# A change to a kernel

A Trainium2 kernel in Tile. Each change is traced through the code before it is run; then its result is given, and at the end why.

## The inputs

From the reference program:

~~~python
D_MODEL = 1024
BATCH = 1
SEQ = 256
DEPTH = 2
HEAD_DIM = 64
ROT_DIM = HEAD_DIM // 4
ROPE_THETA = 500000.0
DIL_GROUPS = ((128, 1), (512, 4), (2048, 16))
HEADS_PER_DIL_GROUP = 2
N_HEADS_A = len(DIL_GROUPS) * HEADS_PER_DIL_GROUP
N_HEADS_B = 6
N_HEADS_M = 4
MOBA_BLOCK = 256
MOBA_TOPK = 3
MOBA_Q_CHUNK = 32
N_MEM = 256
D_FF = 4 * D_MODEL
N_BRANCH = 3
WIDTH_A = N_HEADS_A * HEAD_DIM
WIDTH_A_OUT = HEADS_PER_DIL_GROUP * HEAD_DIM
WIDTH_B = N_HEADS_B * HEAD_DIM
WIDTH_M = N_HEADS_M * HEAD_DIM
D_IN = 3 * WIDTH_A + 3 * WIDTH_B + WIDTH_M + N_BRANCH * D_MODEL
RMS_EPS = 1e-6
NEG_INF = -1e30
DEPTH_2 = 1
GRID_W = 64
CTX_LEN = 256
MLA_HEADS = 8
QK_NOPE = 128
QK_ROPE = 64
V_DIM = 128
Q_LORA = 384
KV_LORA = 256
ROPE_BASE = 10000.0
ROPE_PAIRS = QK_ROPE // 4
Q_BLOCK = 128
ATTN_SCALE = (QK_NOPE + QK_ROPE) ** -0.5
MLA_WIDTH = MLA_HEADS * V_DIM
ML_HEADS = 4
ML_INNER = 1024
ML_HEAD_DIM = ML_INNER // ML_HEADS
QKV_BLOCK = 4
QKV_NBLK = ML_INNER // QKV_BLOCK
def setup_inputs(seed=0):
    out = dict(first_inputs(seed))
    for name, value in second_inputs(seed + 1).items():
        if name != "x":
            out[name + "_2"] = value
    return out
def setup_inputs(seed=0):
    import zlib
    import numpy as np
    out = dict(_drawn_inputs(seed))
    spreads = {}
    factors = {'norm_mix': 2.823,
     'norm_mem': 8.0,
     'ctx_2': 3.395,
     'b_mod_2': 3.679,
     'norm1_2': 8.0,
     'q_norm_2': 8.0,
     'w_uq_2': 3.277,
     'kv_norm_2': 8.0,
     'conv_b_2': 8.0,
     'w_gate_2': 2.681,
     'ml_norm_2': 47.966,
     'ml_skip_2': 8.0,
     'norm2_2': 8.0,
     'final_norm_2': 7.953}
    for name, (base, spread) in spreads.items():
        noise = np.random.default_rng([zlib.crc32(name.encode()), seed]).standard_normal(out[name].shape)
        drawn = base * np.exp(spread * noise) if base else spread * noise
        out[name] = jnp.asarray(drawn.astype(out[name].dtype))
    for name, factor in factors.items():
        out[name] = (out[name] * factor).astype(out[name].dtype)
    return out
~~~

## The kernel

This version passes the check below. Parts that the changes do not touch are left out, as marked.

~~~python
from contextlib import ExitStack
import numpy as np
import concourse.bass as bass
import concourse.tile as tile
from concourse import mybir
from concourse._compat import with_exitstack
FT = mybir.dt.float32
FR = mybir.dt.float32r
AF = mybir.ActivationFunctionType
OP = mybir.AluOpType
AX = mybir.AxisListType
PSUM = bass.MemoryType.PSUM
NEG = -1e30
EPS = 1e-6
PIECE = 512
WR = 4
WH = 4
FA = 3.0
FM = 2.0
PTB = 1
PTL = 1
CV = (None, None, 0, 1, 2, 3, None, None)
BD = 4
# ... lines 24 to 29 stand in the diff
HQ = 20
LP = (2, 1, 2)
E1 = 3
NP = (2, 6)
NL = 3
MS = 2
LAST = (4, 2, 1, 1)
HP = 40
# ... lines 38 to 48 left out
def shape_constants():
# ... lines 50 to 53 left out
    def add(name, a):
# ... lines 55 to 58 left out
        parts.append(a)
# ... lines 60 to 76 left out
    add("ones", np.ones((P, P)))
# ... lines 78 to 88 left out
    split.append(n)
# ... lines 90 to 99 left out
def vec_layout():
    sizes = [("g_mix", 16), ("g_mem", 16), ("g_mlp", 16), ("g_fin", 8), ("c", 8), ("cc", 8), ("b_mod", 48),
# ... lines 102 to 111 left out
def lay_out(i):
# ... lines 113 to 117 left out
    o["xT"] = act_t(g["x"][0])
# ... lines 119 to 140 left out
    o["w_up"] = np.stack([pair_tiles(g["w_up"][l]) for l in range(2)])
# ... lines 142 to 161 left out
class Filler:
    def __init__(self):
        self.q = []
    def add(self, gen):
        self.q.append(gen)
        return gen
    def fill(self, us):
        while us > 0 and self.q:
            try:
                us -= next(self.q[0]) or 0.0
            except StopIteration:
                self.q.pop(0)
    def need(self, gen):
        while gen in self.q:
            try:
                next(self.q[0])
            except StopIteration:
                self.q.pop(0)
def in_turn(*gens):
    gens = list(gens)
    while gens:
        g = gens.pop(0)
        for c in g:
            yield c
            if c is None:
                gens.append(g)
                break
def drain(gen):
    for _ in gen:
        pass
@with_exitstack
def fused_kernel(ctx: ExitStack, tc: tile.TileContext, I, out):
    nc = tc.nc
    V, A, G, PE = nc.vector, nc.scalar, nc.gpsimd, nc.tensor
# ... lines 196 to 198 left out
    per = ctx.enter_context(tc.tile_pool(name="per", bufs=1))
# ... lines 200 to 207 left out
    nc_all = I["consts"].shape[1]
# ... lines 209 to 212 left out
    xT = per.tile([128, 8, 256], FT, name="xT")
# ... lines 214 to 220 left out
    b1p = b1.enter_context(tc.tile_pool(name="b1p", bufs=1, side="right"))
    mbuf = b1p.tile([128, nc_all - csplit[1]], FT, name="mbuf")
# ... lines 223 to 227 left out
    def vc(n, j=0, w=1):
        o = vcols[n][0] + j
        return vbuf[:, o:o + w]
    ident = cv("ident")
    ones = cv("ones")
    def mm(o, l, r, st, sp):
        PE.matmul(o, l, r, start=st, stop=sp, skip_group_check=True)
# ... lines 235 to 239 left out
    def fl_tile(nm):
        return flp.tile([128, 512], FT, tag="fl", name=nm)
    def wk_tile(nm):
        return wk.tile([128, 1024], FT, tag="wk", name=nm)
    def pair(o):
        return o.rearrange("p (m n) -> p m n", m=2)
    def both(row):
        return row[:, None, :].to_broadcast([128, 2, 256])
    def load_w(src, parts=1):
        K, n = src.shape[1], src.shape[2]
        t = wrp.tile([128, 2048], FT, tag="wr", name="wr")
        v = t[:, :K * n].rearrange("p (k n) -> p k n", k=K)
        for a in range(0, K, K // parts):
# ... lines 253 to 258 stand in the diff
    def pieces(v, small=0):
        K, n = v.shape[1], v.shape[2]
        step = max(1, PIECE // n)
        for k0 in [*range(small), *range(small, K, step)]:
            k1 = k0 + 1 if k0 < small else min(K, k0 + step)
            for n0 in range(0, n, PIECE):
                n1 = min(n, n0 + PIECE)
                src = v[:, k0:k1, n0:n1]
                p0 = np_[0] % WH * PIECE
                np_[0] += 1
# ... lines 269 to 275 stand in the diff
                        share[1] -= 1
                        G.tensor_tensor(lv, src, hv.bitcast(FT), op=OP.subtract)
                    else:
                        V.tensor_tensor(lv, src, hv.bitcast(FT), op=OP.subtract)
                yield k0, k1, n0, hv, lv
    def three(o, wh, wl, xh, xl, st, sp):
        mm(o, wh, xh, st, False)
        mm(o, wh, xl, False, False)
        mm(o, wl, xh, False, sp)
    def w_stationary(v, xs, o, small=0, ks=0, first=True, last=True):
        xh, xl = xs
        K, n = v.shape[1], v.shape[2]
        for k0, k1, _, hv, lv in pieces(v, small):
            for k in range(k0, k1):
                for m in range(n // 128):
                    ms = slice(m * 128, (m + 1) * 128)
                    three(o[:, m * 256:(m + 1) * 256], hv[:, k - k0, ms], lv[:, k - k0, ms], xh[:, ks + k],
                          xl[:, ks + k], first and k == 0 and m == 0, last and k == K - 1)
                yield 0.33 * (n // 128)
    def x_stationary(v, xs, os_, ks=None, first=True, last=True):
        xh, xl = xs
        K, n = v.shape[1], v.shape[2]
        koff = ks or 0
        for k0, k1, _, hv, lv in pieces(v):
            for k in range(k0, k1):
                for t in range(2):
                    ts_ = slice(t * 128, (t + 1) * 128)
                    kk = k + koff
                    st, sp = first and k == 0, last and k == K - 1
# ... lines 305 to 312 left out
    def out_banks():
        dw = [wk_tile(f"dn{j}") for j in range(2)]
        return [dw[j // 2][:, (j % 2) * 512:(j % 2) * 512 + 512] for j in range(4)]
    def accumulate(w, dn, xh, xl, kx, first, last):
        def one(k, m, hv, lv, m0, kk):
            ms = slice((m - m0) * 128, (m - m0 + 1) * 128)
            three(dn[m // 2][:, (m % 2) * 256:(m % 2) * 256 + 256], hv[:, kk, ms], lv[:, kk, ms], xh[:, kx + k],
                  xl[:, kx + k], first and k == 0 and m % 2 == 0, last and k == 1)
        if last:
            for q in range(4):
                for k0, k1, _, hv, lv in pieces(w[:, :, q * 256:(q + 1) * 256]):
                    for m in (2 * q, 2 * q + 1):
                        for k in range(k0, k1):
                            one(k, m, hv, lv, 2 * q, k - k0)
        else:
            for k0, k1, n0, hv, lv in pieces(w):
# ... lines 329 to 341 stand in the diff
            A.copy(d[a, :, i], u[a])
            V.tensor_tensor(d[b, :, i], u[a], d[a, :, i].bitcast(FT), op=OP.subtract)
    def square_sum(xv, K, ssum, tp):
        for k in range(K):
            if k == 0:
                A.square(ssum, xv[:, 0])
            else:
                t = tp.tile([128, 256], FT, tag="sq", name="sq", bufs=2)
                A.square(t, xv[:, k])
                G.tensor_tensor(ssum, ssum, t, op=OP.add)
    def rstd_cols(ssum, n, nm, bank=None):
        ps = (bank or acc_tile)("ps_" + nm)
        halves = [ssum] if len(ssum.shape) == 2 else [ssum[:, i] for i in range(ssum.shape[1])]
        for t in range(2):
            for i, v in enumerate(halves):
                mm(ps[:, t:t + 1], v[:, t * 128:(t + 1) * 128], ones[:, 0:1], t + i == 0, i == len(halves) - 1)
        r = sm.tile([128, 2], FT, tag="rc_" + nm, name="rc_" + nm, bufs=2)
        with tc.high_priority(offset=HR):
            V.tensor_scalar(r, ps[:, 0:2], 1.0 / n, EPS, op0=OP.mult, op1=OP.add)
            G.tensor_tensor(r, r, mhalf[:, 0:2], op=OP.pow)
        return r
    def bcast_rows(col2, dst, bank=None):
        ps = (bank or acc_tile)("ps_bc")
        for t in range(2):
# ... lines 366 to 387 stand in the diff
    kml = [b1p.tile([128, 2, 256], FR, name=f"kml{l}") for l in range(2)]
    vm = [b1p.tile([128, 2, 256], FT, name=f"vm{l}") for l in range(2)]
    l0 = ExitStack()
    lp0 = l0.enter_context(tc.tile_pool(name="lp0", bufs=1, reuse_waits="tile"))
    with tc.tile_pool(name="memp", bufs=1) as mp:
        memT = mp.tile([128, 8, 256], FT, name="memT")
        nc.scalar.dma_start(out=vbuf[:, :nv0], in_=I["vecs"][:, :nv0])
        wkm = wrp.tile([128, 2048], FT, tag="wr", name="wr").rearrange("p (k n) -> p k n", k=8)
        for a, b in ((0, 1), (1, 2), (2, 4), (4, 6), (6, 8)):
            nc.sync.dma_start(out=memT[:, a:b], in_=I["memT"][:, a:b])
            nc.sync.dma_start(out=wkm[:, a:b], in_=I["w_mkv"][0, 0][:, a:b])
        wvm = load_w(I["w_mkv"][0, 1], LP[0])
        nc.sync.dma_start(out=cbuf, in_=I["consts"][:, :csplit[0]])
        wkm1 = load_w(I["w_mkv"][1, 0], LP[1])
        nc.sync.dma_start(out=xT, in_=I["xT"])
        nc.sync.dma_start(out=vbuf[:, nv0:nvw], in_=I["vecs"][:, nv0:nvw])
        wvm1 = load_w(I["w_mkv"][1, 1], LP[2])
        nc.sync.dma_start(out=mbuf, in_=I["consts"][:, csplit[1]:])
        nc.sync.dma_start(out=cbuf2, in_=I["consts"][:, csplit[0]:csplit[1]])
        def mem_side(l, o, w):
            mh = mp.tile([128, 8, 256], FR, tag="mh", name="mh", bufs=2)
            ml = mp.tile([128, 8, 256], FR, tag="ml", name="ml", bufs=2)
            g = w_stationary(w, (mh, ml), o, 0 if l else 2)
            for i in range(8):
                split_x(memT[:, i], mh[:, i], ml[:, i], vc("g_mem", l * 8 + i))
                next(g)
            drain(g)
            return mh, ml
        def values(w, xs, o):
            drain(x_stationary(w, xs, (o,)))
        def keep(l, ok, ov):
            if ok is not None:
                u = mp.tile([128, 2, 256], FT, tag="km", name="km")
                V.tensor_tensor(u, pair(ok), both(rb), op=OP.mult)
                kh = kmh[l].rearrange("p (b i) n -> p b i n", i=2)
                for i in range(2):
                    a, b = slice(64 * i, 64 * i + 64), slice(64 - 64 * i, 128 - 64 * i)
                    A.copy(kh[a, :, i], u[a])
                    V.tensor_tensor(kml[l][a], u[a], kh[a, :, i].bitcast(FT), op=OP.subtract)
                    V.tensor_copy(kh[b, :, i], kh[a, :, i].bitcast(FT))
            if ov is not None:
                for t in range(2):
                    A.activation(vm[l][:, t], ov[:, t * 256:(t + 1) * 256], AF.Copy, scale=rc[:, t:t + 1])
        ok = fl_tile("kmem")
        xs = mem_side(0, ok, wkm)
        ssum = mp.tile([128, 256], FT, name="mssum")
        square_sum(memT, 8, ssum, mp)
        ov = fl_tile("vmem")
        values(wvm, xs, ov)
        rc = rstd_cols(ssum, 1024, "mem")
        ok1 = acc_tile("kmem")
        xs = mem_side(1, ok1, wkm1)
        ov1 = wk_tile("vmem")
# ... lines 441 to 447 stand in the diff
    macc = b1p.tile([128, 2, 48], FT, name="macc")
    def layer(l, lp, ap, start):
        hh, hl, ssum = start
        xs = (hh, hl)
        stat = {}
        def stats(c):
# ... lines 454 to 460 stand in the diff
        qm = ap.tile([128, 4, 256], FR, tag="qm", name="qm")
        segs = [(0, 768, "z", 0), (768, 1152, "v", 0), (1152, 1920, "z", 768), (1920, 2304, "v", 384)]
        def rotary(a):
            for t in range(2):
                z4 = zq[t][:, a * 768:(a + 1) * 768].rearrange("p (h d) -> p h d", h=12)
                x1, x2 = z4[:, :, 0:8], z4[:, :, 8:16]
                cb = cv("cos")[:, t * 8:t * 8 + 8][:, None, :].to_broadcast([128, 12, 8])
# ... lines 468 to 473 left out
                V.tensor_tensor(x1, tt[0], tt[1], op=OP.subtract)
                V.tensor_tensor(x2, tt[2], tt[3], op=OP.add)
        def qkv(c):
            zt = [(fl_tile if c % 2 == 0 else acc_tile)(f"z{t}") for t in range(2)]
            for half in range(2):
                yield from x_stationary(load_w(I["w_qkv"][l, c, half]), xs, zt, half * 4, half == 0, half == 1)
            stats(c)
            for a, b, kind, d in segs:
# ... lines 482 to 484 left out
                for t in range(2):
                    dst = (zq[t] if kind == "z" else va[:, t])[:, d + s - a:d + e - a]
                    A.activation(dst, zt[t][:, s - c * 512:e - c * 512], AF.Copy, scale=stat["rc"][:, t:t + 1])
            if c in (1, 3):
                rotary(c // 2)
        def last_qkv():
            ov, oq = fl_tile("v"), fl_tile("qm")
            for half in range(2):
                w = load_w(I["w_qkv"][l, 4, half])
                yield from x_stationary(w[:, :, 0:256], xs, (ov,), half * 4, half == 0, half == 1)
                yield from w_stationary(w[:, :, 256:512], xs, oq, 0, half * 4, half == 0, half == 1)
            for t in range(2):
                A.activation(va[:, t, 512:768], ov[:, t * 256:(t + 1) * 256], AF.Copy, scale=stat["rc"][:, t:t + 1])
            u = ap.tile([128, 2, 256], FT, tag="u0", name="qmu")
            V.scalar_tensor_tensor(u, pair(oq), 0.125, both(stat["rb"]), op0=OP.mult, op1=OP.mult)
            heads_apart(u, qm.rearrange("p (b i) n -> p b i n", i=2))
        qkT = ap.tile([128, 12, 256], FT, tag="qkT", name="qkT")
        def heads_t(b0, nb, q):
# ... lines 503 to 507 left out
            A.activation(qkT[:, b0:b0 + nb], ps[:, :nb * 256].rearrange("p (b n) -> p b n", n=256), AF.Copy,
                         scale=0.125 if q else 1.0)
        gat = ap.tile([128, 24, 256], FT, tag="gat", name="gat")
        def gate_pair(j):
            o = fl_tile("gate")
            yield from w_stationary(load_w(I["w_gates"][l, j]), xs, o)
            gv = gat[:, 2 * j:2 * j + 2]
            V.tensor_tensor(gv, pair(o), both(stat["rb"]), op=OP.mult)
            A.activation(gv, gv, AF.Tanh, scale=0.5)
        oT = {}
        def otile():
            oT["h"] = ap.tile([128, 1536], FR, tag="zq", name="oh", bufs=2).rearrange("p (b n) -> p b n", n=256)
            oT["l"] = ap.tile([128, 1536], FR, tag="zq", name="ol", bufs=2).rearrange("p (b n) -> p b n", n=256)
        def softmax_unit(ps, nb, Gb, w, maskv):
# ... lines 522 to 524 left out
            if maskv is not None:
                s = ap.tile([128, 1024], FT, tag="ssb", name="ssb", bufs=2)
                s3 = s[:, :nb * n].rearrange("p (b g w) -> p b g w", b=nb, g=Gb)
                for b in range(nb):
                    for g in range(Gb):
                        V.tensor_tensor_reduce(out=s3[:, b, g], in0=p3[:, b, g], in1=maskv, scale=1.0, scalar=-3e38,
# ... lines 531 to 542 left out
            V.reciprocal(den[:, :nb, :Gb], den[:, :nb, :Gb])
# ... lines 544 to 616 left out
        def pv_dil():
# ... lines 618 to 626 left out
            split_x(po[:, 0:256], oT["h"][:, 0], oT["l"][:, 0])
        def pv_cau():
            pt = PT["b"].rearrange("p (b n) -> p b n", b=6)
            for bs in ((0, 1), (2,)):
# ... lines 631 to 640 left out
                split_x(po[:, 0:n * 256].rearrange("p (b n) -> p b n", b=n), oT["h"][:, 1 + bs[0]:1 + bs[0] + n],
                        oT["l"][:, 1 + bs[0]:1 + bs[0] + n])
        def pv_mem():
            pt = PT["m"][:, :2048].rearrange("p (h k n) -> p h k n", h=4, k=2)
            po = acc_tile("pvm")
            for b in range(2):
                for kt in range(2):
                    for i in range(2):
                        h = 2 * b + i
                        mm(po[i * 64:i * 64 + 64, b * 256:(b + 1) * 256], vm[l][:, kt, h * 64:h * 64 + 64], pt[:, h, kt],
                           kt == 0 and b == 0, kt == 1)
            split_x(pair(po), oT["h"][:, 4:6], oT["l"][:, 4:6])
        for c in range(3):
            drain(qkv(c))
        c3 = F.add(qkv(3))
        c4 = F.add(last_qkv())
        for j in range(12):
            F.add(gate_pair(j))
        heads_t(0, 3, True)
        heads_t(3, 3, False)
        def second_heads():
            F.need(c4)
            F.fill(2.5)
            heads_t(6, 3, True)
# ... lines 665 to 673 left out
        for pre, (S, T), after in units + [(None, (None, None), None)]:
# ... lines 675 to 689 left out
        yh = lp.tile([128, 8, 256], FR, tag="hh", name="yh")
        yl = lp.tile([128, 8, 256], FR, tag="hl", name="yl")
        branch = (0, 1, 1, 1, 2, 2)
        nb = [0]
        def project(mp_):
            po = []
            for _ in range(3):
                po.append((fl_tile, acc_tile)[nb[0] % 2]("prj"))
                nb[0] += 1
            for k0, k1, _, hv, lv in pieces(load_w(I["w_prj"][l, mp_])):
# ... lines 700 to 706 left out
            for b in range(3):
                V.scalar_tensor_tensor(u[b], gat[:, b * 8 + 2 * mp_:b * 8 + 2 * mp_ + 2], 1.0, pair(po[b]),
                                       op0=OP.add, op1=OP.mult)
            G.tensor_tensor(u[0], u[0], u[1], op=OP.add)
            V.tensor_tensor(u[0], u[0], u[2], op=OP.add)
            sl = slice(2 * mp_, 2 * mp_ + 2)
            A.activation(yh[:, sl], u[0], AF.Copy, scale=0.5)
            V.scalar_tensor_tensor(yl[:, sl], u[0], 0.5, yh[:, sl].bitcast(FT), op0=OP.mult, op1=OP.subtract)
        dn = out_banks()
        for mp_ in range(4):
            project(mp_)
            if mp_:
# ... lines 719 to 755 stand in the diff
        crow = load_w(I["c_row"][:, v:v + 1])[:, 0]
        A.activation(srow[v], crow, AF.Tanh, scale=0.5)
        V.scalar_tensor_tensor(srow[v], srow[v], 1.0, crow, op0=OP.add, op1=OP.mult)
    def mod_rows(a, b, vs, mp):
        for i in range(a, b):
            w = load_w(I["w_modT"][i])
            for j in range(2):
                for v in vs:
                    d = mp.tile([128, 1024], FT, tag="modd", name="modd")
# ... lines 765 to 767 left out
    def modulation(mp):
        srow.append(mp.tile([128, 1024], FT, name="srow1"))
        silu_row(1)
        yield from mod_rows(0, 8, (0, 1), mp)
        for v in range(2):
            V.tensor_tensor(modT[:, v, 0:16], macc[:, v, 0:16], vc("b_mod", 0, 16), op=OP.add)
            V.scalar_tensor_tensor(sc1[:, v], modT[:, v, 8:16], 1.0, vc("n1", 0, 8), op0=OP.add, op1=OP.mult)
    dn = None
    share[0] = SH0
    for l in range(2):
# ... lines 778 to 788 stand in the diff
    rot = [(i + 16) % 32 for i in range(32)]
    def rope2(src, tp):
        r = tp.tile([128, 256], FT, tag="rp0", name="rp0", bufs=2)
        V.stream_shuffle(r, src, rot)
        V.tensor_tensor(r, r, cv("S2"), op=OP.mult)
        u = tp.tile([128, 256], FT, tag="rp1", name="rp1", bufs=2)
        G.tensor_tensor(u, src, cv("C2"), op=OP.mult)
        V.tensor_tensor(u, u, r, op=OP.add)
        return u
    def modulated(src, rb, sc, sh, tp, emit, eng=None):
        for k in range(8):
            t = tp.tile([128, 256], FT, tag="modt", name="modt", bufs=2)
            (eng or V).scalar_tensor_tensor(t, src[:, k], sc[:, k:k + 1], rb, op0=OP.mult, op1=OP.mult)
            emit(k, t, sh[:, k:k + 1])
            yield
    def into(hh, hl):
        def emit(k, t, shc):
            A.activation(hh[:, k], t, AF.Identity, bias=shc)
            V.scalar_tensor_tensor(hl[:, k], t, shc, hh[:, k].bitcast(FT), op0=OP.add, op1=OP.subtract)
        return emit
    def keys_values(s, xs, kn, vt, kpe, tp):
        o = fl_tile("kvl")
        yield from w_stationary(load_w(I["w_in2"][4]), xs, o)
        kvh = tp.tile([128, 2, 256], FR, tag="kvh", name="kvh")
        kvl = tp.tile([128, 2, 256], FR, tag="kvl", name="kvl")
        for k in range(2):
            split_x(o[:, k * 256:(k + 1) * 256], kvh[:, k], kvl[:, k], vc("kvn", k))
        ss = tp.tile([128, 2, 256], FT, tag="sskv", name="sskv")
        A.square(ss, pair(o))
        yield None
        if s == 0:
            o = fl_tile("p5")
            yield from w_stationary(load_w(I["w_in2"][5][:, :, 0:128]), xs, o)
            split_x(o[:, 0:256], *kpe)
        wkk = load_w(I["w_ukv"][0])
        rkb = tp.tile([128, 256], FT, tag="rb", name="rkb", bufs=2)
        os_ = []
        for mp_ in range(2):
            ob = wk_tile("kn")
            for m in (2 * mp_, 2 * mp_ + 1):
                o = ob[:, (m % 2) * 512:(m % 2) * 512 + 512]
                yield from w_stationary(wkk[:, :, m * 256:(m + 1) * 256], (kvh, kvl), o)
                os_.append(o)
                if m == 0:
                    rkv = rstd_cols(ss, 256, "kv")
                elif m == 2:
                    bcast_rows(rkv, rkb)
                if m in KE:
                    with tc.high_priority(offset=HK):
                        for i in range(*KE[m]):
                            V.tensor_tensor(kn[i], pair(os_[i]), both(rkb), op=OP.mult)
            yield None
        wvv = load_w(I["w_ukv"][1])
        for n in range(2):
# ... lines 843 to 845 left out
            for t in range(2):
                for i in range(2):
                    A.activation(vt[2 * n + i][:, t], os_[t][:, i * 256:(i + 1) * 256], AF.Copy, scale=rkv[:, t:t + 1])
            yield None
    def queries(xs, kpe, qn, qp, tp):
        o = fl_tile("p5")
        yield from w_stationary(load_w(I["w_in2"][5]), xs, o)
        kp = tp.tile([128, 256], FT, tag="kp", name="kp")
        A.copy(kp, o[:, 0:256])
        qh = tp.tile([128, 3, 256], FR, tag="qh", name="qh")
        ql = tp.tile([128, 3, 256], FR, tag="ql", name="ql")
        split_x(o[:, 256:512], qh[:, 0], ql[:, 0], vc("qn", 0))
        ss = tp.tile([128, 256], FT, tag="ssum", name="ssq", bufs=2)
        A.square(ss, o[:, 256:512])
        split_x(rope2(kp, tp), *kpe)
        yield None
        o = fl_tile("p6")
        yield from w_stationary(load_w(I["w_in2"][6]), xs, o)
        for k in range(2):
            split_x(o[:, k * 256:(k + 1) * 256], qh[:, 1 + k], ql[:, 1 + k], vc("qn", 1 + k))
            t = tp.tile([128, 256], FT, tag="sq", name="sq", bufs=2)
            A.square(t, o[:, k * 256:(k + 1) * 256])
            V.tensor_tensor(ss, ss, t, op=OP.add)
        yield None
        rqb = tp.tile([128, 256], FT, tag="rb", name="rqb", bufs=2)
        turns = []
        def turn(src, d):
            heads_apart(rope2(src, tp)[:, None, :], d[:, None])
        for c in (2, 0, 1):
            w = load_w(I["w_uq"][c])
            os_ = []
            ob = None if c in QF else wk_tile("uq")
            for hf in range(2):
                o = ob[:, hf * 512:hf * 512 + 512] if ob is not None else fl_tile("uq")
# ... lines 880 to 913 left out
    def ml_features(xs, xc, qT, kT, vex, gp, wg, tp, before=()):
# ... lines 915 to 967 left out
        drain(before)
# ... lines 969 to 976 left out
        ps = acc_tile("gtm")
# ... lines 978 to 989 left out
        A.activation(lf, lf, AF.Exp, scale=-1.0)
        A.activation(lf, lf, AF.Ln, bias=1.0)
        V.tensor_scalar(mn, fv, 0.0, None, op0=OP.min)
        V.tensor_tensor(lf, mn, lf, op=OP.subtract)
        yield 0.3
        yield None
        ps = acc_tile("cum")
# ... lines 997 to 1004 left out
    def rows(gc, t):
# ... lines 1006 to 1010 left out
    def context_rows(gc, ca):
        ps = wk_tile("amax")
# ... lines 1013 to 1019 left out
        for t in range(2):
            ar = rows(gc, t)
            first, second = slice(4 * t, 4 * t + 4), slice(4 - 4 * t, 8 - 4 * t)
# ... lines 1023 to 1137 left out
        A.activation(dst, pair(o), AF.Tanh, scale=0.5)
        yield None
    def readout(hm, ss, xc, tzg, tp):
# ... lines 1141 to 1143 left out
        G.tensor_tensor(ss, ss, mhalf, op=OP.pow)
# ... lines 1145 to 1149 left out
        for j in range(4):
# ... lines 1151 to 1158 left out
            for i in range(2):
                k = 2 * j + i
                A.activation(u[:, i], xc[:, k], AF.Copy, scale=skip[:, k:k + 1])
                V.scalar_tensor_tensor(u[:, i], ps[:, i * 256:(i + 1) * 256], vc("mln", k), u[:, i], op0=OP.mult,
# ... lines 1163 to 1166 left out
    def mla(xs, qn, qp, m2, tga, ys, tp):
        scale = float(192 ** -0.5)
        tg, gens = [], []
        wga = [load_w(I["w_in2"][11 + j]) for j in range(4)]
        load_e(2 + E1)
        for j in range(4):
            t_ = tga[:, 2 * j:2 * j + 2]
            tg.append(t_)
            gens.append(F.add(tanh_pair(wga[j], xs, t_)))
        PT = {}
        def unit(j, t):
            ts_ = slice(t * 128, (t + 1) * 128)
            def S():
                ps = wk_tile("scl")
                for i in range(2):
                    for s in range(2):
                        o = ps[:, i * 512 + s * 256:i * 512 + s * 256 + 256]
                        mm(o, qn[j][:, i, ts_], kn[s][j][:, i], s == 0, False)
                        hi = slice(64 * i, 64 * i + 64)
                        mm(o, qp[j][:, i, ts_], kpe[s][0], False, False)
                        mm(o, qp[j][hi, i, ts_], kpe[s][1][hi], False, True)
# ... lines 1188 to 1192 left out
                V.tensor_scalar(nm, nm, scale, None, op0=OP.mult)
                for i in range(2):
                    A.activation(p[:, i], p3[:, i], AF.Exp, scale=scale, bias=nm[:, i:i + 1],
                                 accum_out=den[:, i:i + 1])
                V.reciprocal(den, den)
# ... lines 1198 to 1210 left out
        def pv(j):
# ... lines 1212 to 1218 left out
            V.scalar_tensor_tensor(u, u, 1.0, pair(o), op0=OP.add, op1=OP.mult)
            V.scalar_tensor_tensor(u, m2[:, :, j * 256:(j + 1) * 256], 0.5, u, op0=OP.mult, op1=OP.add)
            split_x(u, ys[0][:, sl], ys[1][:, sl], 0.5)
        pend, post = None, None
        for n in range(9):
# ... lines 1224 to 1226 left out
            if post is not None:
# ... lines 1228 to 1234 left out
        F.fill(1e9)
        yield
        pv(post)
    x2p = pool(ctx, "x2p")
    b2 = ctx.enter_context(ExitStack())
    bp = pool(b2, "bp")
    kn, vt, qn, qp = [[], []], [[], []], [], []
# ... lines 1242 to 1248 stand in the diff
        src = mp.tile([128, 8, 256], FT, name="ctxT")
        nc.sync.dma_start(out=src, in_=I["ctxT"])
        def context():
            yield
            ssum = mp.tile([128, 256], FT, name="ssc")
            square_sum(src, 8, ssum, mp)
            yield
            yield
            rcc = rstd_cols(ssum, 1024, "in", fl_tile)
            yield
            rbc = mp.tile([128, 256], FT, name="rbc")
            bcast_rows(rcc, rbc, fl_tile)
            yield from modulated(src, rbc, sc1[:, 1], modT[:, 1, 0:8], mp, into(ch, cl))
        def side():
            rg = mod_rows(8, 24, (0,), mp)
            for _ in context():
                yield
                next(rg, None)
                next(rg, None)
# ... lines 1268 to 1274 stand in the diff
    b1.close()
    hh = x2p.tile([128, 8, 256], FR, tag="hh", name="hh")
    hl = x2p.tile([128, 8, 256], FR, tag="hl", name="hl")
    xs = (hh, hl)
    mlx = ctx.enter_context(ExitStack())
    mlx2 = ctx.enter_context(ExitStack())
    mx_ = pool(mlx2, "mlx")
# ... lines 1282 to 1287 left out
    yp = pool(yst, "yp", "right")
    wg = yp.tile([128, 16, 32], FT, tag="yl", name="wg")
    with ExitStack() as es:
        fp = pool(es, "b2c")
        xcc = fp.tile([128, 8, 256], FT, name="xcc")
        def ctx_path():
            yield from in_turn(ml_features((ch, cl), xcc, None, kTc, vex[0], gp, wg, fp, gw),
# ... lines 1295 to 1304 stand in the diff
                if k:
                    eng.tensor_tensor(s_, s_, d, op=OP.add)
            F.fill(FX[2])
        share[0] = SH1[1]
        scg = fp.tile([128, 8], FT, name="scg")
        V.tensor_tensor(scg, sc1[:, 0], vc("g_fin", 0, 8), op=OP.mult)
        F.fill(FX[0])
        r1 = rstd_cols(s1, 1024, "fin")
        ps = acc_tile("ps_s2")
        for t in range(2):
            mm(ps[:, t:t + 1], s2[:, t * 128:(t + 1) * 128], ones[:, 0:1], t == 0, True)
        r2 = fp.tile([128, 2], FT, name="r2")
        V.scalar_tensor_tensor(r2, ps[:, 0:2], 1.0 / 1024, r1, op0=OP.mult, op1=OP.mult)
        V.tensor_tensor(r2, r2, r1, op=OP.mult)
        V.tensor_scalar(r2, r2, EPS, None, op0=OP.add)
        G.tensor_tensor(r2, r2, mhalf[:, 0:2], op=OP.pow)
        V.tensor_tensor(r2, r2, r1, op=OP.mult)
        F.fill(FX[1])
        rb2 = fp.tile([128, 256], FT, name="rb2")
        bcast_rows(r2, rb2)
        rb1 = fp.tile([128, 256], FT, name="rb1")
        bcast_rows(r1, rb1)
        for _ in modulated(xT, rb2, scg, modT[:, 0, 0:8], fp, into(hh, hl)):
            F.fill(FX[3])
            next(gw, None)
            next(gw, None)
        share[0] = SH1[2]
# ... lines 1332 to 1335 left out
        lb_ps = fl_tile("lb0")
        sw = fp.tile([128, 8, 16], FT, name="sw")
        V.tensor_tensor(sw, vc("wrt", 0, 128).rearrange("p (k e) -> p k e", k=8),
                        sh2[:, :, None].to_broadcast([128, 8, 16]), op=OP.mult)
        sws = fp.tile([128, 16], FT, name="sws")
        V.tensor_reduce(sws, sw.rearrange("p k e -> p e k"), axis=AX.X, op=OP.add)
        mm(lb_ps[:, 0:16], ones, sws, True, True)
        V.tensor_copy(lb0, lb_ps[:, 0:16])
        for k in range(8):
            A.activation(xT[:, k], xT[:, k], AF.Copy, scale=vc("g_fin", k))
            G.tensor_tensor(xT[:, k], xT[:, k], rb1, op=OP.mult)
# ... lines 1347 to 1349 left out
    with ExitStack() as es:
# ... lines 1351 to 1354 left out
        share[0] = SH2
        gates = [tanh_pair(7 + 8 * i + j, xs, tzg[i][:, 2 * j:2 * j + 2]) for j in range(4) for i in range(2)]
        with ExitStack() as e2:
            mlf = ml_features(xs, xc, qT, kT, vex[1], gp, wg, pool(e2, "b2f"))
            def context_gates():
                gates_per_token(gp[0], gt[0])
                gp.append(mx_.tile([128, 256], FT, tag="gp", name="gp1"))
                yield from log_gates(gt[0], gc[0], mx_)
                for _ in range(NL):
                    yield None
                yield from context_rows(gc[0], ca)
            drain(in_turn(mlf, context_gates(), *gates[:NG]))
        share[0] = SH3
# ... lines 1368 to 1372 left out
        next(lg)
        next(lg)
        F.fill(FL)
        drain(lg)
# ... lines 1377 to 1381 left out
    for j in range(4):
        kn[1].append(bq.tile([128, 2, 256], FT, name=f"kn1{j}"))
        qn.append(bq.tile([128, 2, 256], FT, name=f"qn{j}"))
        qp.append(bq.tile([128, 2, 256], FR, name=f"qp{j}"))
        vt[1].append(bq.tile([128, 2, 256], FT, name=f"vt1{j}"))
    kpe.append([bq.tile([128, 256], FR, name="kpe1" + n) for n in "hl"])
    with ExitStack() as es:
        tp = pool(es, "b2k")
        g2 = F.add(in_turn(keys_values(1, xs, kn[1], vt[1], kpe[1], tp), queries(xs, kpe[1], qn, qp, tp)))
        readout(hm, ss, xc, tzg, tp)
        F.need(g2)
    order_e = [(G4, n, i) for G4 in range(4) for n in ("gate", "up", "down") for i in range(16)]
# ... lines 1394 to 1452 left out
    rt = ctx.enter_context(tc.tile_pool(name="rt", bufs=1, side="right", reuse_waits="tile"))
# ... lines 1454 to 1473 left out
    for j in range(4):
# ... lines 1475 to 1478 left out
        drain(po[j])
# ... lines 1480 to 1487 left out
    rc = rt.tile([128, 2], FT, name="rc2")
# ... lines 1489 to 1501 left out
    V.tensor_reduce(nm, lb, axis=AX.X, op=OP.max, negate=True)
# ... lines 1503 to 1506 left out
    ht = x2p.tile([128, 2, 1024], FT, tag="hh", name="ht")
# ... lines 1508 to 1522 left out
    ps = acc_tile("affT")
# ... lines 1524 to 1529 left out
        V.max(out=m8, in_=wkv if r else aT)
# ... lines 1531 to 1538 left out
    V.scalar_tensor_tensor(gt, aT, th, one, op0=OP.is_gt, op1=OP.mult, accum_out=above)
    V.tensor_scalar(eq, aT, th, None, op0=OP.is_equal)
    V.tensor_tensor_scan(pre, one, gt, 0.0, op0=OP.mult, op1=OP.add)
    G.tensor_tensor(gt, pre, gt, op=OP.mult)
    V.tensor_tensor_scan(wkv, one, eq, above, op0=OP.mult, op1=OP.add)
    V.tensor_tensor(eq, wkv, eq, op=OP.mult)
    V.tensor_tensor(pre, gt, eq, op=OP.add)
    ps = acc_tile("slot")
# ... lines 1547 to 1566 left out
            o = acc_tile("xs")[:, 0:128]
# ... lines 1568 to 1574 left out
        o = acc_tile("xs")[:, 0:384]
# ... lines 1576 to 1580 left out
    rows = xT.rearrange("p (v k) n -> p v (k n)", v=2)
# ... lines 1582 to 1591 left out
        ps = acc_tile("gsl")
# ... lines 1593 to 1599 left out
        V.tensor_reduce(gsl, gs, axis=AX.X, op=OP.add)
# ... lines 1601 to 1603 left out
                ps = fl_tile("rows")
# ... lines 1605 to 1609 left out
    drain(rg)
# ... lines 1611 to 1617 left out
    for G4 in range(4):
# ... lines 1619 to 1626 left out
        up = [acc_tile(f"up{j}") for j in range(2)]
# ... lines 1628 to 1663 left out
        for _ in range(n):
# ... lines 1665 to 1681 left out
    V.tensor_scalar(r, r, EPS, None, op0=OP.add)
# ... lines 1683 to 1710 left out
~~~

## The check

Each version is built for the chip and then run in the instruction-level simulator with its race detector on. The run must end, and the outputs must be finite and agree with the reference within bounds. A version can fail by a data race, a semaphore race, a deadlock, NaN or inf, wrong values, a read of memory that it has not written, or a refusal by the build. The simulator fills memory that was never written with NaN and refuses most reads of bytes that still belong to an earlier tile. Tile gives a tile its slot at its first write; tiles of one tag take their slots in the order in which the code first writes them, while other ready work may be reordered; a deadlock over slots is found when the kernel is built. The race detector takes semaphore waits and drains, with what follows from them, as order. Queue order serves between TensorE's matmuls and transposes, except in the row-tile case below; on another engine it does not order a compute instruction's write after an earlier compute instruction's read, whatever the distance. It also counts as data races, when nothing orders them, two engines on one PSUM bank and 32-partition quadrant, reads included; two matmuls from different row tiles of one tiling mode into one bank and quadrant; and two Pool instructions in which different Q7 cores both read or both write the same 16 partitions, the cores being counted from each operand's start partition. A wait on an engine's compute instruction covers its earlier compute instructions. Most reads of SBUF or PSUM bytes last written under another tensor's name are refused, padding included.

## Change 1, to the kernel above

~~~diff
--- before.py
+++ after.py
@@ -24,6 +24,10 @@
 QF = (2, 1)
 AB = 0
 HB = 20
+HS = 0
+ST = 0.34
+PK = (1, 3, 5, 7)
+MC = 1
 HR = 40
 HK = 20
 KE = {2: (0, 2), 3: (2, 4)}
@@ -253,6 +257,7 @@
             nc.sync.dma_start(out=v[:, a:a + K // parts], in_=src[:, a:a + K // parts])
         return v
     share = [0.0, 0.0]
+    ahead = [HP]
     whi = whl.tile([128, WH * PIECE], FR, tag="whi", name="whi")
     wlo = whl.tile([128, WH * PIECE], FR, tag="wlo", name="wlo")
     np_ = [0]
@@ -269,7 +274,7 @@
                 sz = (k1 - k0) * (n1 - n0)
                 hv = whi[:, p0:p0 + sz].rearrange("p (k n) -> p k n", k=k1 - k0)
                 lv = wlo[:, p0:p0 + sz].rearrange("p (k n) -> p k n", k=k1 - k0)
-                with tc.high_priority(offset=HP):
+                with tc.high_priority(offset=ahead[0]):
                     A.copy(hv, src)
                     share[1] += share[0]
                     if share[1] >= 1:
@@ -329,13 +334,13 @@
                 for k in range(k0, k1):
                     for m in range(n0 // 128, n0 // 128 + hv.shape[2] // 128):
                         one(k, m, hv, lv, n0 // 128, k - k0)
-    def split_x(src, hi, lo, scale=None):
+    def split_x(src, hi, lo, scale=None, eng=None):
         if scale is None:
             A.copy(hi, src)
             V.tensor_tensor(lo, src, hi.bitcast(FT), op=OP.subtract)
         else:
             A.activation(hi, src, AF.Copy, scale=scale)
-            V.scalar_tensor_tensor(lo, src, scale, hi.bitcast(FT), op0=OP.mult, op1=OP.subtract)
+            (eng or V).scalar_tensor_tensor(lo, src, scale, hi.bitcast(FT), op0=OP.mult, op1=OP.subtract)
     def heads_apart(u, d):
         for i in range(2):
             a, b = slice(64 * i, 64 * i + 64), slice(64 - 64 * i, 128 - 64 * i)
@@ -366,22 +371,34 @@
             across(ps[:, t * 128:(t + 1) * 128], col2[:, t:t + 1], t == 0)
         with tc.high_priority(offset=HB):
             V.tensor_copy(dst, ps[:, 0:256])
-    def updated(dn):
+    def updated(dn, rows=None, tp=None):
         for j in range(4):
-            if dn:
-                V.tensor_tensor(xT[:, 2 * j:2 * j + 2], xT[:, 2 * j:2 * j + 2], pair(dn[j]), op=OP.add)
+            xv = xT[:, 2 * j:2 * j + 2]
+            if rows is not None:
+                t = tp.tile([128, 2, 256], FT, tag="sq", name="upd", bufs=2)
+                V.tensor_tensor(t, pair(dn[j]), both(rows), op=OP.mult)
+                V.tensor_tensor(xv, xv, t, op=OP.add)
+            elif dn:
+                V.tensor_tensor(xv, xv, pair(dn[j]), op=OP.add)
             yield 2 * j
             yield 2 * j + 1
-    def split_and_sum(dn, g0, tp):
+    def split_tiles(ks, g0, tp):
         hh = tp.tile([128, 8, 256], FR, tag="hh", name="hh")
         hl = tp.tile([128, 8, 256], FR, tag="hl", name="hl")
-        ssum = tp.tile([128, 256], FT, tag="ssum", name="ssum", bufs=2)
-        for k in updated(dn):
-            split_x(xT[:, k], hh[:, k], hl[:, k], vc(g0[0], g0[1] + k))
-            sq = ssum if k == 0 else tp.tile([128, 256], FT, tag="sq", name="sq", bufs=2)
-            A.square(sq, xT[:, k])
-            if k:
+        for k in ks:
+            split_x(xT[:, k], hh[:, k], hl[:, k], vc(g0[0], g0[1] + k), G if k in PK else None)
+            yield hh, hl
+    def squares(ssum, tp):
+        for j in range(4):
+            sq = tp.tile([128, 2, 256], FT, tag="sq", name="sq", bufs=2) if j else ssum
+            A.square(sq, xT[:, 2 * j:2 * j + 2])
+            if j:
                 G.tensor_tensor(ssum, ssum, sq, op=OP.add)
+            yield
+    def split_and_sum(ks, g0, tp):
+        *_, (hh, hl) = split_tiles(ks, g0, tp)
+        ssum = tp.tile([128, 2, 256], FT, tag="ssum", name="ssum")
+        drain(squares(ssum, tp))
         return hh, hl, ssum
     nv0 = vcols["bg"][0]
     kmh = [b1p.tile([128, 4, 256], FR, name=f"kmh{l}") for l in range(2)]
@@ -441,7 +458,7 @@
         values(wvm1, xs, ov1[:, 0:512])
         rb = mp.tile([128, 256], FT, name="mrb")
         bcast_rows(rc, rb)
-        first = split_and_sum(None, ("g_mix", 0), lp0)
+        first = split_and_sum(range(8), ("g_mix", 0), lp0)
         keep(0, ok, ov)
         keep(1, ok1, ov1)
     srow = [b1p.tile([128, 1024], FT, name="srow")]
@@ -454,7 +471,7 @@
             if c == 0:
                 stat["rc"] = rstd_cols(ssum, 1024, "mix", wk_tile)
             elif c == 1:
-                stat["rb"] = lp.tile([128, 256], FT, tag="rb", name="rb", bufs=2)
+                stat["rb"] = lp.tile([128, 256], FT, tag="rb", name="rb")
                 bcast_rows(stat["rc"], stat["rb"], wk_tile)
         zq = [ap.tile([128, 1536], FT, tag="zq", name=f"zq{t}", bufs=2) for t in range(2)]
         va = ap.tile([128, 2, 768], FT, tag="va", name="va")
@@ -719,37 +736,43 @@
                 accumulate(load_w(I["w_out"][l, mp_ - 1]), dn, yh, yl, 2 * mp_ - 2, mp_ == 1, False)
         accumulate(load_w(I["w_out"][l, 3]), dn, yh, yl, 6, False, True)
         return dn
-    def mlp(l, mp, side, dn):
-        hh, hl, ssum = split_and_sum(dn, ("g_mlp", l * 8), mp)
-        rb = mp.tile([128, 256], FT, tag="rb", name="rb", bufs=2)
+    def mlp(l, mp, side, dn, rs2):
+        ahead[0], share[0] = HS, ST
+        *_, xs = split_tiles(updated(dn), ("g_mlp", l * 8), mp)
         dn = out_banks()
         def up(c):
             o = acc_tile("up")
-            return o, w_stationary(load_w(I["w_up"][l, c]), (hh, hl), o)
+            return o, w_stationary(load_w(I["w_up"][l, c]), xs, o)
         def relu2(o):
             r = mp.tile([128, 2, 256], FT, tag="ur", name="ur", bufs=2)
-            V.scalar_tensor_tensor(r, pair(o), 0.0, both(rb), op0=OP.max, op1=OP.mult)
-            A.square(r, r)
+            A.activation(r, pair(o), AF.Relu)
             uh = mp.tile([128, 2, 256], FR, tag="uh", name="uh", bufs=2)
             ul = mp.tile([128, 2, 256], FR, tag="ul", name="ul", bufs=2)
-            split_x(r, uh, ul)
+            A.square(uh, r)
+            A.square(r, r)
+            V.tensor_tensor(ul, r, uh.bitcast(FT), op=OP.subtract)
             return uh, ul
+        ssum = mp.tile([128, 2, 256], FT, tag="ssum", name="ssum")
+        sq = squares(ssum, mp)
         o, g = up(0)
         drain(g)
-        rc = rstd_cols(ssum, 1024, "mlp", fl_tile)
+        ahead[0], share[0] = HP, 0.0
         for c in range(1, 16):
-            o2, g = up(c)
-            if c == 1:
-                next(g)
-                next(g)
-                bcast_rows(rc, rb, fl_tile)
-                prev = relu2(o)
+            prev = relu2(o)
+            o, g = up(c)
             drain(g)
-            cur = relu2(o2)
             accumulate(load_w(I["w_down"][l, c - 1]), dn, *prev, 0, c == 1, False)
-            prev = cur
-            for _ in range(side[1]):
+            if 2 <= c < 6:
+                next(sq, None)
+            elif c == 8:
+                ps = fl_tile("ps_mlp")
+                for i in range(2):
+                    mm(ps[:, 0:256], ones, ssum[:, i], i == 0, i == 1)
+                V.tensor_scalar(rs2, ps[:, 0:256], 1.0 / 1024, EPS, op0=OP.mult, op1=OP.add)
+                V.reciprocal(rs2, rs2)
+            for _ in range(side[1] if c >= MC else 0):
                 next(side[0], None)
+        prev = relu2(o)
         accumulate(load_w(I["w_down"][l, 15]), dn, *prev, 0, False, True)
         return dn
     def silu_row(v):
@@ -778,11 +801,12 @@
         with (ExitStack() if l else l0) as es:
             lp = es.enter_context(tc.tile_pool(name=f"lp{l}", bufs=1, reuse_waits="tile")) if l else lp0
             ap = es.enter_context(tc.tile_pool(name=f"ap{l}", bufs=1, reuse_waits="tile"))
-            dn = layer(l, lp, ap, split_and_sum(dn, ("g_mix", l * 8), lp) if l else first)
+            dn = layer(l, lp, ap, split_and_sum(updated(dn, rs2, lp), ("g_mix", l * 8), lp) if l else first)
         if l == 0:
             with tc.tile_pool(name="mp0", bufs=1, reuse_waits="tile") as mp:
                 mod = modulation(mp)
-                dn = mlp(l, mp, (mod, MS), dn)
+                rs2 = b1p.tile([128, 256], FT, name="rs2")
+                dn = mlp(l, mp, (mod, MS), dn, rs2)
                 drain(mod)
     def pool(st, nm, side="left"):
         return st.enter_context(tc.tile_pool(name=nm, bufs=1, side=side, reuse_waits="tile"))
@@ -1242,7 +1266,8 @@
     for j in range(4):
         kn[0].append(bp.tile([128, 2, 256], FT, name=f"kn0{j}"))
         vt[0].append(bp.tile([128, 2, 256], FT, name=f"vt0{j}"))
-    kpe = [[bp.tile([128, 256], FR, name="kpe0" + n) for n in "hl"]]
+    kpe = [[bp.tile([128, 256], FR, name="kpe0h")]]
+    rs2 = bp.tile([128, 256], FT, tag="kpe0l", name="rs2")
     ch = x2p.tile([128, 8, 256], FR, tag="xc", name="ch")
     cl = x2p.tile([128, 8, 256], FR, tag="hm", name="cl")
     with tc.tile_pool(name="mp1", bufs=1, reuse_waits="tile") as mp:
@@ -1268,7 +1293,7 @@
                 yield
             yield from rg
         sg = side()
-        dn = mlp(1, mp, (sg, 2), dn)
+        dn = mlp(1, mp, (sg, 2), dn, rs2)
         drain(sg)
         V.tensor_tensor(modT[:, 0, 16:48], macc[:, 0, 16:48], vc("b_mod", 16, 32), op=OP.add)
         V.scalar_tensor_tensor(sc1[:, 2], modT[:, 0, 32:40], 1.0, vc("n2", 0, 8), op0=OP.add, op1=OP.mult)
@@ -1295,10 +1320,11 @@
                                keys_values(0, (ch, cl), kn[0], vt[0], kpe[0], fp))
         share[0] = SH1[0]
         gw = gate_weights(wg, yp)
+        kpe[0].append(bp.tile([128, 256], FR, tag="kpe0l", name="kpe0l"))
         cg = F.add(ctx_path())
         s1 = fp.tile([128, 256], FT, name="s1")
         s2 = fp.tile([128, 256], FT, name="s2")
-        for k in updated(dn):
+        for k in updated(dn, rs2, fp):
             for s_, sc, eng in ((s1, 1.0, G), (s2, vc("g_fin", k), V)):
                 d = s_ if k == 0 else fp.tile([128, 256], FT, tag="sqf", name="sq", bufs=3)
                 A.activation(d, xT[:, k], AF.Square, scale=sc)
~~~

### Trace

1. The hunks, in the diff's order.
 - Constants `HS`, `ST`, `PK`, `MC`, and `ahead = [HP]`, which now feeds `tc.high_priority(offset=ahead[0])` around the weight splits.
 - `split_x` gains `eng`. The lo half may go to Pool.
 - `updated` gains `rows` and `tp`. It scales each PSUM result into a `sq`-tag tile before adding to `xT`.
 - `split_and_sum` is cut into `split_tiles` and `squares`. `ssum` becomes `[128, 2, 256]` in one buffer, and the squares are pairs of columns.
 - `lp0`'s call passes `range(8)`. The layer's `rb` falls from two buffers to one.
 - `mlp` drops `rb`, squares an unscaled relu, and writes `rs2` at `c == 8`.
 - `rs2` is a `b1p` tile for layer 0, and for layer 1 a `bp` tile under tag `kpe0l`. The tile `kpe0l` itself is created later.
 - The last `updated` takes `rs2` and `fp`.

2. Does the new algebra hold? Before, `r = max(o,0)*rb`, then squared. With `rb = (mean+eps)^-0.5`, the square is `max(o,0)^2 * rb^2`. The factor depends on the token only, and the token is the free column of `o` and of `dn`. It therefore commutes with the `w_down` product. Now `rs2 = 1/(sum/1024 + EPS)`, and `updated` multiplies `pair(dn[j])` by `both(rows)`, shape `[128,2,256]`. Every printed consumer of an `mlp` result is such a call: `updated(dn, rs2, lp)` and `updated(dn, rs2, fp)`. The `dn` that `layer` returns still goes through plain `updated(dn)`. The values agree.

3. Is the sum complete when `rs2` is made? `next(sq, None)` runs for c = 2, 3, 4, 5. The first call writes `ssum` from columns 0:2. The second to fourth square columns 2:4, 4:6 and 6:8 into `sq` and add on Pool before yielding. Four calls, four pairs. At c = 8 two matmuls go to `ps[:,0:256]`: `ssum[:,0]` with start, `ssum[:,1]` without. By the Trainium skill's PSUM page the first clears the bank's bits and sets its columns, so the second adds. All eight k-tiles are counted, and `ones` spreads the total over 128 partitions. c reaches 15, so the block always runs.

4. `rstd_cols` with the three-dimensional `ssum`: `halves` has two entries. For t=0, i=0 start is set; t=0, i=1 adds; t=1, i=0 lands in a column whose bits that start cleared, so it overwrites; t=1, i=1 adds. The result is right.

5. Generators. `*_, xs = split_tiles(updated(dn), ...)` exhausts the generator, and the last yielded pair is `(hh, hl)`. For k = 0, `updated` writes columns 0:2 and yields 0; k = 1 reuses them; k = 7 comes after columns 6:8 are written. Each split of `xT[:, k]` follows its update in the code, so the dependency is recorded. In layer 0 the conditional keeps `updated(dn, rs2, lp)` from being evaluated, and `rs2` exists by l = 1.

6. Could Pool refuse the new operand? `G.scalar_tensor_tensor(lo, src, scale, hi...)` runs for k = 1, 3, 5, 7. Only `split_tiles` passes `eng`, so `src` is `xT[:, k]`, `scale` is a `vbuf` column and `lo` is in `hl`: all SBUF, all from partition 0. The rule that GpSimd cannot access PSUM is met. Each core stays on the same 16 partitions in every such instruction, so no two cores share them. The Trainium skill does not list this op for Pool; a builder refusal would be the open risk here, and nothing printed shows one.

7. The new relu: `A.activation(r, pair(o), AF.Relu)`, `A.square(uh, r)`, `A.square(r, r)`, then `V.tensor_tensor(ul, r, uh)`. The in-place square must follow the read of `r` by the previous ScalarE instruction. Both touch a Tile tile, so the write-after-read is tracked and given its wait. `uh` holds rounded r², and `r` becomes full r² before the subtraction. With `r`, `uh` and `ul` on two buffers each, trip c makes `prev` from the old `o`, fills a new `o`, then accumulates `prev`. At most one `prev` is live when the next is written. On c = 15, `o` is up(15), and after the loop `prev = relu2(o)` feeds `w_down` 15. Down indices 0 to 15 are each used once, start only at c = 1, last only at 15.

8. PSUM tiles in `mlp`: the incoming `dn` is read out wholly by `updated(dn)` before `out_banks()` tiles get their first write. At c = 8 `ps_mlp` takes a `fl` tile whose only readers follow at once, on VectorE. The context's `rstd_cols` and `bcast_rows` take `fl` tiles the same way, between generator steps, so none is held across another's first write.

9. Tag `sq`. In `lp`, `upd` and the squares are both `[128,2,256]`, two buffers, each consumed right after it is written. In `mp1`, `square_sum` shares the tag with a `[128,256]` tile; it writes and reads the same half of the slot, so no padding is read. Space: `lp` gains 2 KiB for `sq` and loses 1 KiB for `rb`; `mp` gains 2 and loses 2; `b1p` gains 1; `fp` gains up to 4 KiB for `upd`. The totals sit in left-out lines and cannot be formed.

10. The shared slot `kpe0l`, one buffer. Layer 1's `rs2` is written at c = 8, and its last read is `updated(dn, rs2, fp)` at j = 3, yielding k = 6. `kpe0l` is first written by `split_x(o[:, 0:256], *kpe)` in `keys_values(0, ...)`, inside `ctx_path`. Can the list be short then? `kpe[0].append(...)` precedes `F.add(ctx_path())`, and the call receives that same list. Can the write come before the last `rs2` read? `F.fill(FX[2])` runs inside the loop, so the value of `FX` matters and is left out. Before that split stand `ml_features` up to its first turn, the whole `kvl` projection, and another `ml_features` turn. Even if reached, the write only waits for the slot. The remaining reads of `rs2` need `dn`, `xT` and `upd`, none of which needs `kpe0l`, so no printed cycle forms, since other ready work may pass. The split writes all 256 columns of both kpe tiles before `mla` reads `kpe[0][1]`.

11. `ahead` and `share`: `HS = 0` changes priority only, and both are reset after up(0). With `ST = 0.34` some lo splits go to Pool, with SBUF operands `wr`, `whi` and `wlo`. Layer 1 then runs with share 0. Values do not change.

12. Forecast: no fault is certain on any schedule. The riskiest new access is the write of `kpe0l` over `rs2`, closed by the append before `F.add(ctx_path())` and the slot wait on the last `updated` read. What remains is space in `b2c` and Pool's acceptance of the new op. A pass is expected.

Verdict before the run: it passes the check (chance of passing: 80 in 100).

### Result

The version was refused by the build.

~~~text
ValueError: I-440: Engine Pool is invalid for TensorScalarPtr instruction. Must be DVE. A scalar_tensor_tensor runs only on the Vector engine (DVE), and the compiler refuses the program. Use nc.vector.scalar_tensor_tensor
  line 461, in fused_kernel: first = split_and_sum(range(8), ("g_mix", 0), lp0)
  line 399, in split_and_sum: *_, (hh, hl) = split_tiles(ks, g0, tp)
  line 389, in split_tiles: split_x(xT[:, k], hh[:, k], hl[:, k], vc(g0[0], g0[1] + k), G if k in PK else None)
  line 343, in split_x: (eng or V).scalar_tensor_tensor(lo, src, scale, hi.bitcast(FT), op0=OP.mult, op1=OP.subtract)
~~~

## Trying a fix

The build refuses Pool for `scalar_tensor_tensor`, which runs only on the Vector engine. Step 6 left that acceptance open. The change makes `split_tiles` pass `G` for k in `PK` = 1, 3, 5, 7, and `(eng or V).scalar_tensor_tensor` follows it. In `first`, k = 0 goes to VectorE and k = 1 is the first refusal. A repair that keeps the offload can supply the same low half on Pool with an op the kernel already runs there. ScalarE can write the scaled column into an fp32 `sq` tile, after which `split_x` needs only a `tensor_tensor` subtract. Mending `split_x` and `split_tiles` keeps the offload and covers both layers and `mlp`. `modulated` has the same `eng or V` form, but its printed calls pass no engine.

~~~diff
--- before.py
+++ after.py
@@ -338,8 +338,8 @@
         if scale is None:
             A.copy(hi, src)
-            V.tensor_tensor(lo, src, hi.bitcast(FT), op=OP.subtract)
+            (eng or V).tensor_tensor(lo, src, hi.bitcast(FT), op=OP.subtract)
         else:
             A.activation(hi, src, AF.Copy, scale=scale)
-            (eng or V).scalar_tensor_tensor(lo, src, scale, hi.bitcast(FT), op0=OP.mult, op1=OP.subtract)
+            V.scalar_tensor_tensor(lo, src, scale, hi.bitcast(FT), op0=OP.mult, op1=OP.subtract)
     def heads_apart(u, d):
         for i in range(2):
@@ -387,5 +387,10 @@
         hl = tp.tile([128, 8, 256], FR, tag="hl", name="hl")
         for k in ks:
-            split_x(xT[:, k], hh[:, k], hl[:, k], vc(g0[0], g0[1] + k), G if k in PK else None)
+            if k in PK:
+                t = tp.tile([128, 256], FT, tag="sq", name="gx", bufs=2)
+                A.activation(t, xT[:, k], AF.Copy, scale=vc(g0[0], g0[1] + k))
+                split_x(t, hh[:, k], hl[:, k], eng=G)
+            else:
+                split_x(xT[:, k], hh[:, k], hl[:, k], vc(g0[0], g0[1] + k))
             yield hh, hl
     def squares(ssum, tp):
~~~

Pool now receives only a `tensor_tensor` subtract on SBUF operands from partition 0, as in `pieces`. The temporary adds no space, because `squares` already gives tag `sq` two larger buffers in each of these pools. Each temporary is read at once and only in its 256 written columns, so no slot cycle forms. The first refusal may hide others: pool space with the larger `sq`, or the shared `kpe0l` slot. Those make up most of the remaining risk. Chance of passing: 74 in 100.

The patched version passed the check.

The run confirms that the refusal is gone; the patched version was not run on a chip. The patch cures the fault: Pool keeps a `tensor_tensor` subtract for the columns in `PK`. It gives up the single fused op there, adding one ScalarE pass for each such column and more turns on the two `sq` slots. `modulated` still accepts an `eng` that would repeat the slip, though no printed call passes one.

## Why change 1 failed

The rule that decides the case is the builder's own, given in its message: a `scalar_tensor_tensor` is accepted on the Vector engine alone, wherever its operands lie. Before the change `split_x` had no `eng` and named `V` outright in the branch with the scale, so no caller could send the op to Pool.

On a chip. The build refuses this version, so no program exists and nothing reaches a chip.

The trace in hindsight. Step 6 reached the place and left it unsettled. It quoted `G.scalar_tensor_tensor(lo, src, scale, hi...)`, checked SBUF operands and the partitions of the cores, and wrote that "nothing printed shows" a refusal. It named a builder refusal as the open risk, and step 12 named it again, yet step 12 gave the riskiest access as the write of `kpe0l` and forecast a pass, although only the operands' memory had been shown legal, not the instruction. Its "no fault is certain on any schedule" is false, because the refusal depends on no schedule and stops every build of this version, so the forecast of a pass fell with it.

The printed code gave a hint, not proof: in the elementwise lines shown, `G` gets only `tensor_tensor`, while `scalar_tensor_tensor` is on `V` wherever the engine is fixed.

The refused run reached neither the `kpe0l` slot of step 10 nor the space that step 9 could not total. The patched version leaves those lines as they are and passed, so in it the pools fit and the slot caused no fault that the check finds.

To carry over. When a change moves an instruction to another engine, check that the engine has that very instruction before checking its operands' memory; here a `scalar_tensor_tensor` with a per-partition scale was given to Pool, and by the message it runs only on the Vector engine.
